# Weighted sum of the two expert outputs per token in the MoE tail: half-tile layout, stacked-identity weights, shorter output delay

A Trainium2 kernel in raw Bass, reviewed for correctness before it was run.

## The reference

~~~python
import jax
import jax.numpy as jnp
from jax import lax
import numpy as np
D_MODEL = 1024
BATCH = 1
SEQ = 2048
DEPTH = 1
DEC_BATCH = 8
DEC_SEQ = 8
PAST_LEN = 4096
PAGE_SIZE = 128
HEAD_DIM = 64
N_HEADS = D_MODEL // HEAD_DIM
SWA_HEADS = N_HEADS // 2
GDN_HEADS = N_HEADS - SWA_HEADS
SWA_KV_HEADS = 2
GQA_GROUP = SWA_HEADS // SWA_KV_HEADS
WINDOW = 128
ATTN_SCALE = HEAD_DIM ** -0.5
GDN_DK = HEAD_DIM
GDN_DV = HEAD_DIM
CONV_W = 4
GDN_CHUNK = 64
N_GROUPS = 8
EXPERTS_PER_GROUP = 8
N_EXPERTS = N_GROUPS * EXPERTS_PER_GROUP
TOP_K_IN_GROUP = 2
D_EXPERT = D_MODEL // 4
MOE_BLOCK = 128
EPS = 1e-6
SWA_Q = SWA_HEADS * HEAD_DIM
SWA_KV = SWA_KV_HEADS * HEAD_DIM
GDN_QK = GDN_HEADS * GDN_DK
GDN_V = GDN_HEADS * GDN_DV
GDN_CONV_CH = 2 * GDN_QK + GDN_V
D_MIX = SWA_Q + GDN_V
IN_SPLITS = (SWA_Q,
             SWA_Q + SWA_KV,
             SWA_Q + 2 * SWA_KV,
             SWA_Q + 2 * SWA_KV + GDN_CONV_CH,
             SWA_Q + 2 * SWA_KV + GDN_CONV_CH + GDN_V,
             SWA_Q + 2 * SWA_KV + GDN_CONV_CH + GDN_V + GDN_HEADS)
D_IN = SWA_Q + 2 * SWA_KV + GDN_CONV_CH + GDN_V + 2 * GDN_HEADS
kernel_name = 'hymba_swa_sink_gdn_hier_moe_step'
def rmsnorm(x, g):
    xf = x.astype(jnp.float32)
    y = xf * lax.rsqrt(jnp.mean(xf * xf, axis=-1, keepdims=True) + EPS)
    return (y * g.astype(jnp.float32)).astype(x.dtype)
def l2norm(x):
    return x * lax.rsqrt(jnp.sum(x * x, axis=-1, keepdims=True) + EPS)
def sink_softmax(s, sink):
    m = jnp.maximum(jnp.max(s, axis=-1, keepdims=True), sink)
    p = jnp.exp(s - m)
    return p / (jnp.sum(p, axis=-1, keepdims=True) + jnp.exp(sink - m))
def swa_prompt(q, k, v, sinks):
    B, S = q.shape[0], q.shape[1]
    nb = S // WINDOW
    qb = q.reshape(B, nb, WINDOW, SWA_KV_HEADS, GQA_GROUP, HEAD_DIM)
    kb = k.reshape(B, nb, WINDOW, SWA_KV_HEADS, HEAD_DIM)
    vb = v.reshape(B, nb, WINDOW, SWA_KV_HEADS, HEAD_DIM)
    pad = ((0, 0), (1, 0), (0, 0), (0, 0), (0, 0))
    kk = jnp.concatenate([jnp.pad(kb, pad)[:, :-1], kb], axis=2)
    vv = jnp.concatenate([jnp.pad(vb, pad)[:, :-1], vb], axis=2)
    s = jnp.einsum('bnqhgd,bnkhd->bnhgqk', qb, kk, preferred_element_type=jnp.float32) * ATTN_SCALE
    qi = WINDOW + jnp.arange(WINDOW)[:, None]
    kj = jnp.arange(2 * WINDOW)[None, :]
    band = (kj <= qi) & (qi - kj < WINDOW)
    has_prev = (jnp.arange(nb) > 0)[:, None, None] | (kj >= WINDOW)[None]
    mask = band[None] & has_prev
    s = jnp.where(mask[None, :, None, None], s, -jnp.inf)
    p = sink_softmax(s, sinks.astype(jnp.float32).reshape(SWA_KV_HEADS, GQA_GROUP, 1, 1))
    o = jnp.einsum('bnhgqk,bnkhd->bnqhgd', p.astype(vv.dtype), vv)
    return o.reshape(B, S, SWA_Q)
def swa_sample(q, k, v, k_buf, v_buf, sinks):
    Bd, T = q.shape[0], q.shape[1]
    Wb = k_buf.shape[1]
    kk = jnp.concatenate([k_buf.astype(k.dtype), k.reshape(Bd, T, SWA_KV_HEADS, HEAD_DIM)], axis=1)
    vv = jnp.concatenate([v_buf.astype(v.dtype), v.reshape(Bd, T, SWA_KV_HEADS, HEAD_DIM)], axis=1)
    qg = q.reshape(Bd, T, SWA_KV_HEADS, GQA_GROUP, HEAD_DIM)
    s = jnp.einsum('bqhgd,bkhd->bhgqk', qg, kk, preferred_element_type=jnp.float32) * ATTN_SCALE
    qpos = Wb + jnp.arange(T)[:, None]
    kpos = jnp.arange(Wb + T)[None, :]
    mask = (kpos <= qpos) & (qpos - kpos < WINDOW)
    s = jnp.where(mask, s, -jnp.inf)
    p = sink_softmax(s, sinks.astype(jnp.float32).reshape(SWA_KV_HEADS, GQA_GROUP, 1, 1))
    o = jnp.einsum('bhgqk,bkhd->bqhgd', p.astype(vv.dtype), vv)
    return o.reshape(Bd, T, SWA_Q), kk[:, -Wb:], vv[:, -Wb:]
def causal_short_conv(x_ext, w):
    T = x_ext.shape[1] - (CONV_W - 1)
    out = x_ext[:, 0:T] * w[0]
    for i in range(1, CONV_W):
        out = out + x_ext[:, i:i + T] * w[i]
    return jax.nn.silu(out)
def chunked_gated_delta(q, k, v, g, beta, S0):
    B, T, H, dk = q.shape
    dv = v.shape[-1]
    C = GDN_CHUNK
    n = -(-T // C)
    pad = n * C - T
    def blocks(x):
        x = jnp.pad(x, [(0, 0), (0, pad)] + [(0, 0)] * (x.ndim - 2))
        x = x.reshape((B, n, C) + x.shape[2:])
        return jnp.moveaxis(x, (1, 3), (0, 2))
    qc, kc, vc, bc = blocks(q), blocks(k), blocks(v), blocks(beta)
    gc = jnp.cumsum(blocks(g), axis=-1)
    causal = jnp.tril(jnp.ones((C, C), bool))
    strict = jnp.tril(jnp.ones((C, C), bool), -1)
    decay = jnp.exp(jnp.where(causal, gc[..., :, None] - gc[..., None, :], -jnp.inf))
    kb = kc * bc[..., None]
    L = jnp.where(strict, jnp.einsum('nbhcd,nbhjd->nbhcj', kb, kc) * decay, 0.0)
    A = L + jnp.eye(C, dtype=L.dtype)
    rhs = jnp.concatenate([vc * bc[..., None], kb * jnp.exp(gc)[..., None]], axis=-1)
    sol = lax.linalg.triangular_solve(A, rhs, left_side=True, lower=True, unit_diagonal=True)
    u, w = sol[..., :dv], sol[..., dv:]
    qk = jnp.einsum('nbhcd,nbhjd->nbhcj', qc, kc) * decay
    q_dec = qc * jnp.exp(gc)[..., None]
    k_dec = kc * jnp.exp(gc[..., -1:] - gc)[..., None]
    g_tot = jnp.exp(gc[..., -1])
    def step(S, xs):
        u_c, w_c, qk_c, qd_c, kd_c, gt_c = xs
        v_new = u_c - jnp.einsum('bhcd,bhdv->bhcv', w_c, S)
        o_c = jnp.einsum('bhcd,bhdv->bhcv', qd_c, S) + jnp.einsum('bhcj,bhjv->bhcv', qk_c, v_new)
        S = S * gt_c[..., None, None] + jnp.einsum('bhcd,bhcv->bhdv', kd_c, v_new)
        return S, o_c
    S_fin, o = lax.scan(step, S0, (u, w, qk, q_dec, k_dec, g_tot))
    o = jnp.moveaxis(o, (0, 2), (1, 3)).reshape(B, n * C, H, dv)[:, :T]
    return o, S_fin
def gated_deltanet(c, z, a, b, S0, A_log, dt_bias, norm_w):
    B, T = c.shape[0], c.shape[1]
    cf = c.astype(jnp.float32)
    q = l2norm(cf[..., :GDN_QK].reshape(B, T, GDN_HEADS, GDN_DK)) * (GDN_DK ** -0.5)
    k = l2norm(cf[..., GDN_QK:2 * GDN_QK].reshape(B, T, GDN_HEADS, GDN_DK))
    v = cf[..., 2 * GDN_QK:].reshape(B, T, GDN_HEADS, GDN_DV)
    beta = jax.nn.sigmoid(b.astype(jnp.float32))
    g = -jnp.exp(A_log.astype(jnp.float32)) * jax.nn.softplus(a.astype(jnp.float32) + dt_bias.astype(jnp.float32))
    o, S = chunked_gated_delta(q, k, v, g, beta, S0.astype(jnp.float32))
    o = o * lax.rsqrt(jnp.mean(o * o, axis=-1, keepdims=True) + EPS) * norm_w.astype(jnp.float32)
    o = o * jax.nn.silu(z.astype(jnp.float32).reshape(B, T, GDN_HEADS, GDN_DV))
    return o.reshape(B, T, GDN_V).astype(c.dtype), S
def routed_expert_mlps(x, expert_ids, gates, w_gate, w_up, w_down):
    N, D = x.shape
    A = expert_ids.shape[0] * expert_ids.shape[1]
    e_flat = expert_ids.reshape(A)
    tok_flat = jnp.arange(A, dtype=jnp.int32) // TOP_K_IN_GROUP
    g_flat = gates.reshape(A)
    order = jnp.argsort(e_flat)
    e_s, tok_s, g_s = e_flat[order], tok_flat[order], g_flat[order]
    counts = jnp.zeros((N_EXPERTS,), jnp.int32).at[e_flat].add(1)
    start = jnp.cumsum(counts) - counts
    padded = (counts + MOE_BLOCK - 1) // MOE_BLOCK * MOE_BLOCK
    p_end = jnp.cumsum(padded)
    dest = (p_end - padded)[e_s] + (jnp.arange(A, dtype=jnp.int32) - start[e_s])
    n_blocks = (A + N_EXPERTS * (MOE_BLOCK - 1) + MOE_BLOCK - 1) // MOE_BLOCK
    P = n_blocks * MOE_BLOCK
    tok_buf = jnp.zeros((P,), jnp.int32).at[dest].set(tok_s)
    gate_buf = jnp.zeros((P,), jnp.float32).at[dest].set(g_s)
    blk_expert = jnp.minimum(
        jnp.searchsorted(p_end, jnp.arange(n_blocks, dtype=jnp.int32) * MOE_BLOCK, side='right'),
        N_EXPERTS - 1)
    def expert_block(args):
        tb, eb = args
        xb = x[tb]
        h = jax.nn.silu(xb @ w_gate[eb]) * (xb @ w_up[eb])
        return h @ w_down[eb]
    y_buf = lax.map(expert_block, (tok_buf.reshape(n_blocks, MOE_BLOCK), blk_expert))
    y = jnp.zeros((N, D), jnp.float32).at[tok_buf].add(
        y_buf.reshape(P, D).astype(jnp.float32) * gate_buf[:, None])
    return y.astype(x.dtype)
def hierarchical_moe(x, w_rg, b_rg, w_re, b_re, w_gate, w_up, w_down):
    B, T, D = x.shape
    xt = x.reshape(B * T, D)
    xf = xt.astype(jnp.float32)
    group_p = jax.nn.softmax(xf @ w_rg.astype(jnp.float32), axis=-1)
    g_sel = jnp.argmax(group_p + b_rg.astype(jnp.float32), axis=-1)
    g_w = jnp.take_along_axis(group_p, g_sel[:, None], axis=-1)
    e_logits = (xf @ w_re.astype(jnp.float32)).reshape(B * T, N_GROUPS, EXPERTS_PER_GROUP)
    e_logits = jnp.take_along_axis(e_logits, g_sel[:, None, None], axis=1)[:, 0]
    e_p = jax.nn.softmax(e_logits, axis=-1)
    _, e_loc = lax.top_k(e_p + b_re.astype(jnp.float32)[g_sel], TOP_K_IN_GROUP)
    e_w = jnp.take_along_axis(e_p, e_loc, axis=-1)
    e_w = e_w / jnp.sum(e_w, axis=-1, keepdims=True)
    expert_ids = (g_sel[:, None] * EXPERTS_PER_GROUP + e_loc).astype(jnp.int32)
    y = routed_expert_mlps(xt, expert_ids, g_w * e_w, w_gate, w_up, w_down)
    return y.reshape(B, T, D)
def setup_inputs(seed: int = 0) -> dict:
    key = jax.random.key(seed)
    ks = jax.random.split(key, 24)
    f32 = jnp.float32
    w_buf = min(WINDOW, PAST_LEN)
    def nrm(k, shape, s):
        return jax.random.normal(k, shape, f32) * s
    dt = jnp.exp(jax.random.uniform(ks[10], (DEPTH, GDN_HEADS), f32, np.log(1e-3), np.log(1e-1)))
    return {
        'x_prompt': nrm(ks[0], (BATCH, SEQ, D_MODEL), 1.0),
        'x_sample': nrm(ks[1], (DEC_BATCH, DEC_SEQ, D_MODEL), 1.0),
        'cache_swa_k': nrm(ks[2], (DEPTH, DEC_BATCH, w_buf, SWA_KV_HEADS, HEAD_DIM), 1.0),
        'cache_swa_v': nrm(ks[3], (DEPTH, DEC_BATCH, w_buf, SWA_KV_HEADS, HEAD_DIM), 1.0),
        'state_gdn_conv': nrm(ks[4], (DEPTH, DEC_BATCH, CONV_W - 1, GDN_CONV_CH), 1.0),
        'state_gdn': nrm(ks[5], (DEPTH, DEC_BATCH, GDN_HEADS, GDN_DK, GDN_DV), 0.1),
        'norm_mix': 1.0 + nrm(ks[6], (DEPTH, D_MODEL), 0.02),
        'w_in': nrm(ks[7], (DEPTH, D_MODEL, D_IN), D_MODEL ** -0.5),
        'swa_sinks': nrm(ks[8], (DEPTH, SWA_HEADS), 0.5),
        'gdn_conv_w': nrm(ks[9], (DEPTH, CONV_W, GDN_CONV_CH), 0.5),
        'gdn_A_log': jnp.log(jax.random.uniform(ks[11], (DEPTH, GDN_HEADS), f32, 1.0, 16.0)),
        'gdn_dt_bias': dt + jnp.log(-jnp.expm1(-dt)),
        'gdn_norm_w': 1.0 + nrm(ks[12], (DEPTH, GDN_DV), 0.02),
        'w_out': nrm(ks[13], (DEPTH, D_MIX, D_MODEL), D_MIX ** -0.5),
        'norm_ffn': 1.0 + nrm(ks[14], (DEPTH, D_MODEL), 0.02),
        'w_router_group': nrm(ks[15], (DEPTH, D_MODEL, N_GROUPS), D_MODEL ** -0.5),
        'b_router_group': nrm(ks[16], (DEPTH, N_GROUPS), 0.01),
        'w_router_expert': nrm(ks[17], (DEPTH, D_MODEL, N_EXPERTS), D_MODEL ** -0.5),
        'b_router_expert': nrm(ks[18], (DEPTH, N_GROUPS, EXPERTS_PER_GROUP), 0.01),
        'w_exp_gate': nrm(ks[19], (DEPTH, N_EXPERTS, D_MODEL, D_EXPERT), D_MODEL ** -0.5),
        'w_exp_up': nrm(ks[20], (DEPTH, N_EXPERTS, D_MODEL, D_EXPERT), D_MODEL ** -0.5),
        'w_exp_down': nrm(ks[21], (DEPTH, N_EXPERTS, D_EXPERT, D_MODEL), D_EXPERT ** -0.5),
        'norm_final': 1.0 + nrm(ks[22], (D_MODEL,), 0.02),
    }
def reference(x_prompt, x_sample, cache_swa_k, cache_swa_v, state_gdn_conv, state_gdn,
              norm_mix, w_in, swa_sinks, gdn_conv_w, gdn_A_log, gdn_dt_bias, gdn_norm_w, w_out,
              norm_ffn, w_router_group, b_router_group, w_router_expert, b_router_expert,
              w_exp_gate, w_exp_up, w_exp_down, norm_final):
    hp, hs = x_prompt, x_sample
    Bp = x_prompt.shape[0]
    kp_l, vp_l, ks_l, vs_l, cp_l, cs_l, sp_l, ss_l = [], [], [], [], [], [], [], []
    for l in range(DEPTH):
        u_p = rmsnorm(hp, norm_mix[l]) @ w_in[l]
        u_s = rmsnorm(hs, norm_mix[l]) @ w_in[l]
        q_p, k_p, v_p, c_p, z_p, a_p, b_p = jnp.split(u_p, IN_SPLITS, axis=-1)
        q_s, k_s, v_s, c_s, z_s, a_s, b_s = jnp.split(u_s, IN_SPLITS, axis=-1)
        o_swa_p = swa_prompt(q_p, k_p, v_p, swa_sinks[l])
        kp_l.append(k_p.reshape(Bp, -1, SWA_KV_HEADS, HEAD_DIM)[:, -WINDOW:])
        vp_l.append(v_p.reshape(Bp, -1, SWA_KV_HEADS, HEAD_DIM)[:, -WINDOW:])
        o_swa_s, kbuf_s, vbuf_s = swa_sample(q_s, k_s, v_s, cache_swa_k[l], cache_swa_v[l], swa_sinks[l])
        ks_l.append(kbuf_s)
        vs_l.append(vbuf_s)
        ext_p = jnp.concatenate([jnp.zeros((Bp, CONV_W - 1, GDN_CONV_CH), c_p.dtype), c_p], axis=1)
        ext_s = jnp.concatenate([state_gdn_conv[l].astype(c_s.dtype), c_s], axis=1)
        cp_l.append(ext_p[:, -(CONV_W - 1):])
        cs_l.append(ext_s[:, -(CONV_W - 1):])
        S0_p = jnp.zeros((Bp, GDN_HEADS, GDN_DK, GDN_DV), jnp.float32)
        o_gdn_p, S_p = gated_deltanet(causal_short_conv(ext_p, gdn_conv_w[l]), z_p, a_p, b_p, S0_p,
                                      gdn_A_log[l], gdn_dt_bias[l], gdn_norm_w[l])
        o_gdn_s, S_s = gated_deltanet(causal_short_conv(ext_s, gdn_conv_w[l]), z_s, a_s, b_s, state_gdn[l],
                                      gdn_A_log[l], gdn_dt_bias[l], gdn_norm_w[l])
        sp_l.append(S_p.astype(state_gdn.dtype))
        ss_l.append(S_s.astype(state_gdn.dtype))
        hp = hp + jnp.concatenate([o_swa_p, o_gdn_p], axis=-1) @ w_out[l]
        hs = hs + jnp.concatenate([o_swa_s, o_gdn_s], axis=-1) @ w_out[l]
        hp = hp + hierarchical_moe(rmsnorm(hp, norm_ffn[l]), w_router_group[l], b_router_group[l],
                                   w_router_expert[l], b_router_expert[l],
                                   w_exp_gate[l], w_exp_up[l], w_exp_down[l])
        hs = hs + hierarchical_moe(rmsnorm(hs, norm_ffn[l]), w_router_group[l], b_router_group[l],
                                   w_router_expert[l], b_router_expert[l],
                                   w_exp_gate[l], w_exp_up[l], w_exp_down[l])
    y_prompt = rmsnorm(hp, norm_final)
    y_sample = rmsnorm(hs, norm_final)
    new_swa_k_prompt = jnp.stack(kp_l, axis=0)
    new_swa_v_prompt = jnp.stack(vp_l, axis=0)
    new_swa_k_sample = jnp.stack(ks_l, axis=0)
    new_swa_v_sample = jnp.stack(vs_l, axis=0)
    new_conv_prompt = jnp.stack(cp_l, axis=0)
    new_conv_sample = jnp.stack(cs_l, axis=0)
    new_gdn_prompt = jnp.stack(sp_l, axis=0)
    new_gdn_sample = jnp.stack(ss_l, axis=0)
    return (y_prompt, y_sample, new_swa_k_prompt, new_swa_v_prompt, new_swa_k_sample, new_swa_v_sample,
            new_conv_prompt, new_conv_sample, new_gdn_prompt, new_gdn_sample)
_drawn_inputs = setup_inputs
def setup_inputs(seed=0):
    import zlib
    import numpy as np
    out = dict(_drawn_inputs(seed))
    spreads = {}
    factors = {'swa_sinks': 8.0, 'norm_ffn': 2.826, 'norm_final': 2.824}
    for name, (base, spread) in spreads.items():
        noise = np.random.default_rng([zlib.crc32(name.encode()), seed]).standard_normal(out[name].shape)
        drawn = base * np.exp(spread * noise) if base else spread * noise
        out[name] = jnp.asarray(drawn.astype(out[name].dtype))
    for name, factor in factors.items():
        out[name] = (out[name] * factor).astype(out[name].dtype)
    return out
~~~

## The kernel before

This version passed the check below.

Parts that the change does not touch are left out, as marked.

~~~python
import math
from contextlib import ExitStack
import numpy as np
import concourse.bass as bass
from concourse import mybir
F32 = mybir.dt.float32
I32 = mybir.dt.int32
U32 = mybir.dt.uint32
ALU = mybir.AluOpType
ACT = mybir.ActivationFunctionType
AX = mybir.AxisListType.X
P = 128
D = 1024
SEQ = 2048
NT = SEQ // P
ABSENT = 1 << 20
DB, DT = 8, 8
NS = DB * DT
NTOK = SEQ + NS
TILES = NT + 1
H = 8
HD = 64
KVH = 2
W = 128
CW = 4
CC = 3 * H * HD
QKV = H * HD + 2 * KVH * HD
ZAB = H * HD + 2 * H
DIN = QKV + CC + ZAB
KC = D // P
NG, EPG = 8, 8
NE = NG * EPG
NR = NG + NE
DE = D // 4
EPS = 1e-6
ATT = HD ** -0.5
SLEVELS = [2, 4]
SAMPLES = 5
STEPS = [2, 4, 8, 16]
BL = 32
PLACES = TILES
SPILL = 48
HOMES = TILES * P
GROUPS = [(0, 5), (5, 10), (10, 13), (13, 17)]
WHOLE = float(3 << 22)
NEG = -1e30
def constants():
# ... lines 48 to 78 left out
    c["qscale"] = np.tile(np.where(np.arange(2 * H) < H, HD ** -0.5, 1.0), (P, 1))
# ... lines 80 to 88 left out
    c["route"] = np.concatenate([
        np.tile(NG - np.arange(NG), (P, 1)), np.full((P, NG), -1.0), rowid.reshape(P, -1), np.tile(room - 1, (P, 1)),
        (i < NS)[:, None], np.tile(room, (P, 1)), np.tile(i, (P, 1)), np.tile(P * np.arange(1, PLACES), (P, 1)),
# ... lines 92 to 94 left out
CONST_SHAPES = {k: v.shape for k, v in constants().items()}
ROUTE = {}
# ... lines 97 to 99 left out
ROUTE_MIX = ROUTE["live"].stop
ROUTE_ALL = ROUTE["place0"].stop
class Chain:
    def __init__(self, eng, sem):
        self.eng, self.sem, self.base, self.n = eng, sem, 0, 0
    def at(self, base):
        self.base, self.n = base, 0
    def __call__(self, ins):
        self.n += 1
        ins.then_inc(self.sem, 1)
        self.eng.wait_ge(self.sem, self.base + self.n)
class Phase(ExitStack):
    def __init__(self, nc, prefix):
        super().__init__()
        self.nc, self.prefix, self.sems = nc, prefix, []
    def sb(self, name, shape, dt=F32):
        return self.enter_context(self.nc.sbuf_tensor(self.prefix + name, shape, dt))
    def psum(self, shape, name="ps"):
        return self.enter_context(self.nc.psum_tensor(self.prefix + name, shape, F32))
    def sem(self, name):
        self.sems.append(self.enter_context(self.nc.semaphore(self.prefix + name)))
# ... lines 121 to 150 left out
class Count:
# ... lines 152 to 154 left out
    def after(self, eng, t, k=None):
        if t >= 0:
            here = self.short if t == SAMPLES else self.n
            lost = self.n - self.short if t > SAMPLES else 0
            eng.wait_ge(self.sem, self.n * t - lost + (here if k is None else min(k, here)))
def project_in(nc, A, S, room_out):
    WK, WC, WZ, WV = H * HD, H * HD + KVH * HD, H * HD + KVH * HD + CC, 2 * H * HD + KVH * HD + CC
    WAB = WV + KVH * HD
    ST, SN = 4, SEQ // 4
    WINDOWS = (4, 0, 1, 2, 3)
    JOBS = [("conv", c) for c in (4, 5, 6, 7, 0, 1, 2, 3, 8, 9, 10, 11)] + [("values", k) for k in range(4)]
    JOBS += [("window", m) for m in WINDOWS] + [("gate", k) for k in range(4)]
    NJ = len(JOBS)
    TURN_AT, SQUARE_AT, NORM_AT = {2: 0, 4: 1, 6: 2, 8: 3}, {0: 0, 2: 1, 4: 2, 6: 3}, {1: 0, 3: 1, 5: 2, 7: 3}
    SQUARES = {2: (0,), 3: (1,), 4: (2,), 5: (3,), 8: (4, 5), 9: (6, 7)}
    SUMS_AT, KEEP_AT, SCALE_AT = {7: 1, 11: 0}, 11, 17
    STORE_AT = {18: (0, 1), 19: (2, 3)}
    ROOTS = {11: (0,), 12: (1,), 16: (2, 3)}
    BACKS = {17 + k: (k,) for k in range(8)}
    LAST_BACKS = {17 + k: (2 * k, 2 * k + 1) for k in range(4)}
    SAMPLE_AT, LAST_AT = {3: 0, 4: 1, 5: 2}, 18
    TURNED_AT, CONV_AT, SAMPLE_SUMS_AT, WIDE_AT, SAMPLE_BACK_AT = {6: 0, 7: 1, 8: 2}, 9, 11, 12, 16
    SPREAD_AT, SAMPLE_SCALE_AT, MIXED_AT = 15, 14, 17
    LAST_VALUES, FIRST_WINDOW = JOBS.index(("values", 3)), JOBS.index(("window", WINDOWS[0]))
    BACK_BANK = [7, 4, 5]
    LATER = [("gate", k) for k in range(4)]
# ... lines 181 to 184 left out
    ORDER = [job_at(s, n)[0] for s in range(ST) for n in range(NJ) if job_at(s, n)[0]]
    ON_ACT = [k in ("conv", "values") for k in ORDER]
# ... lines 187 to 191 left out
    with Phase(nc, "p1_") as ctx:
# ... lines 193 to 238 left out
        TH = TILES * H
# ... lines 240 to 258 left out
        LOADS = [(WC + 512, 512), (WC, 512), (WC + 1024, 512), (WV, 144), (0, 640), (WZ, 512)]
        SOURCE = {0: 0, WC: QKV, WC + 512: QKV + 512, WC + 1024: QKV + 1024, WZ: QKV + CC}
        w_loaded = {at: sem(f"w{at}_in") for at, _ in LOADS}
        PIECES = [(0, H * HD, "qkv", 0), (WK, WC, "qkv", WK), (WC, WZ, "conv", 0), (WZ, WV, "z", 0),
                  (WV, WAB, "qkv", WC)]
        MOVES = sum(max(lo, 512 * g) < min(hi, 512 * (g + 1)) for g in range(6) for lo, hi, _, _ in PIECES)
# ... lines 265 to 282 left out
        def _(sp):
# ... lines 284 to 291 left out
            sp.dma_start(gain[:], A["norm_mix"].to_broadcast([P, D])).then_inc(on["consts_in"], 16)
            sp.dma_start(ident[:], A["c_ident"]).then_inc(on["consts_in"], 16)
            load_x(2)
            load_x(3)
# ... lines 296 to 480 left out
        def _(act):
# ... lines 482 to 508 left out
            def tanh(q, c):
                summed_taps.after(act, q)
                silu_done.after(act, q - 2)
                nc.scalar.activation(th[q % 2][:], y[:, c, :], ACT.Tanh, scale=0.5).then_inc(tanh_done.sem, 1)
            def square_y(s, i, c):
                silu_done.after(act, 12 * s + i)
# ... lines 515 to 548 left out
            def sample_tanh():
                act.wait_ge(on["s_summed"], 1)
                nc.scalar.activation(s_tmp, s_y, ACT.Tanh, scale=0.5).then_inc(on["s_tanh"], 1)
            def sample_squares():
                act.wait_ge(on["s_silu"], 1)
# ... lines 554 to 565 left out
            for s in range(ST):
                for n in range(NJ + 1):
# ... lines 568 to 613 left out
                    if s == ST - 1 and n == FIRST_WINDOW + 1:
                        act.wait_ge(on["gates_in"], 32)
                        nc.scalar.activation(log_rate[:], log_rate[:], ACT.Exp).then_inc(on["rate_ready"], 1)
                        act.wait_ge(on["abs_ready"], 1)
                        nc.scalar.activation(eg, eg, ACT.Exp, scale=-1.0).then_inc(on["exps_ready"], 1)
                        act.wait_ge(on["exps_ready"], 1)
                        nc.scalar.activation(eg, eg, ACT.Ln, bias=1.0).then_inc(on["log_ready"], 1)
                    if s == ST - 1 and n == FIRST_WINDOW + 2:
                        act.wait_ge(on["soft_ready"], 1)
                        nc.scalar.activation(gb[:, :, H:2 * H], eg[:, :, H:], ACT.Exp, scale=-1.0).then_inc(on["gb_ready"], 1)
        @block.vector
        def _(dve):
# ... lines 626 to 659 left out
            def gate(t, job):
                acc_done.after(dve, job)
                dve.wait_ge(z_out[t % 2], 16 * (t // 2))
                nc.vector.tensor_copy(zst[t % 2][:], ps[:, job % 4, :]).then_inc(freed_vec.sem, 1)
            def scale(s, u):
                (keys_spread if u else queries_spread).after(dve, s)
                for c in range(4):
# ... lines 667 to 780 left out
        def _(pe):
# ... lines 782 to 897 left out
            pe.wait_ge(on["w_conv_in"], 16)
            tr(ps[:, 6, 0:CW * CC // P], taps_in, ident[0:CW * CC // P, 0:CW * CC // P]).then_inc(on["taps_turned"], 1)
            for s in range(ST):
                xt_vec.after(pe, 4 * s + 3)
# ... lines 902 to 1047 left out
def mix_prompt(nc, A, S, O, K):
    GH, KV = H * HD, KVH * HD
    NL = len(STEPS)
    NQ, SI = NT + 1, SAMPLES
    with Phase(nc, "p3_") as ctx:
# ... lines 1053 to 1123 left out
        GROUP_AT, EXPERTS_AT, PLACE_AT = {8: 0, 11: 1, 14: 2}, {9: 0, 12: 1, 15: 2}, {10: 0, 13: 1, 16: 2}
        SEND_AT = {10: (0, 0, 5), 11: (0, 5, 10), 13: (1, 0, 5), 14: (1, 5, 10), 16: (2, 0, 6)}
        def lg_of(t):
            return lg[:, t % 10, :]
        GATE_BANK = [7, 6, 5, 4]
# ... lines 1129 to 1157 left out
        FIRST = [(upto, A["c_upto"]), (after, A["c_after"]), (ones, A["c_ones"]), (ident, A["c_ident"])]
        SECOND = [(half, A["c_half"]), (blocks, A["c_blocks"].rearrange("p (l e) -> p l e", l=NL + 2))]
        THIRD = [(band0, A["c_band0"]), (band, A["c_band"]),
# ... lines 1161 to 1163 left out
        WEIGHTS = [(w_out[v * HD:(v + 1) * HD, 2 * a:2 * a + 2],
# ... lines 1165 to 1170 left out
        FIRST_IN, SECOND_IN, THIRD_IN, WEIGHTS_IN = (16 * len(x) for x in (FIRST, SECOND, THIRD, WEIGHTS))
        SMALL_S = [(s_upto, A["c_s_upto"]), (s_after, A["c_s_after"]), (own_seq, A["c_s_own"]),
# ... lines 1173 to 1177 left out
        SAMPLES_IN = 16 * len(SMALL_S)
        COPIES = []
# ... lines 1180 to 1289 left out
        def _(pool):
# ... lines 1291 to 1360 left out
            def place_rows(g):
# ... lines 1362 to 1364 left out
                own(nc.gpsimd.tensor_tensor(rank[:, 0:c.n + 1, :], rank[:, 0:c.n + 1, :], bc(base, [P, c.n + 1, NE], 1), ALU.add))
                own(nc.gpsimd.tensor_copy(K["base"][:], rank[:, c.n, :]))
                own(nc.gpsimd.tensor_tensor(c.chosen, c.chosen, bc(rank[:, 0:c.n, :], [P, c.n, 2, NE], 2), ALU.mult))
                size = NE
# ... lines 1369 to 1409 left out
        def _(act):
# ... lines 1411 to 1482 left out
            def gate_tanh(t):
                b = t % 2
                act.wait_ge(z_in[b], use(t))
                zs_ready.after(act, t - 1)
                nc.scalar.activation(th[:], zs[b][:], ACT.Tanh, scale=0.5).then_inc(th_ready.sem, 1)
            def turned_probabilities(t, n):
                if t == SI:
# ... lines 1490 to 1528 left out
            def logits(t):
# ... lines 1530 to 1532 left out
                if t == SI - 3:
                    nc.scalar.activation(es[:], ps[:, 2, P:P + 2 * H], ACT.Exp)
                    for a in two:
                        hp = slice(a * HD, (a + 1) * HD)
                        ins = nc.scalar.activation(s_gt[hp], ps[hp, 2, 2 * P:2 * P + DB * H].rearrange(
                            "p (b m a) -> p a m b", b=DB, a=2)[:, a], ACT.Exp)
# ... lines 1539 to 1549 left out
            def sample_products():
                act.wait_ge(on["s_products"], 1)
                oss_ready.after(act, SI - 1)
                for a in two:
                    hp = slice(a * HD, (a + 1) * HD)
                    ins = nc.scalar.copy(s_prod[hp].rearrange("p c m t -> p (c m t)"), ps[hp, 4 + a, :])
                ins.then_inc(on["s_prod_ready"], 1)
# ... lines 1557 to 1622 left out
        def _(dve):
# ... lines 1624 to 1678 left out
            def sample_terms():
                b = SI % 2
                scale = bc(es[0:NS, 0:H], [NS, H, HD], 2)
                dve.wait_ge(on["s_exps"], 1)
                qs_done.after(dve, SI)
                v_done.after(dve, SI - 1)
                tt(r[0:NS], ps[0:NS, 4, :].rearrange("p (h d) -> p h d", h=H), scale, ALU.mult).then_inc(on["r_own"], 1)
                mix_ready.after(dve, SI - 1)
                tt(o[0:NS], ps[0:NS, 5, :].rearrange("p (h d) -> p h d", h=H), scale, ALU.mult).then_inc(qs_read.sem, 1)
                dve.wait_ge(kv_in[b], use(SI))
                dve.wait_ge(on["r_own"], SI + 1)
# ... lines 1690 to 1699 left out
            def state_terms(t):
# ... lines 1701 to 1703 left out
                ksqs = ps[:, 4:6, :].rearrange("p a (c m d) -> p a c m d", c=2, m=4)
                scale = bc(e_up[:, data(t), :].rearrange("p (m a) -> p a m", a=2), [P, 2, 4, HD], 3)
                qs_done.after(dve, t)
                v_done.after(dve, t - 1)
                tt(odd_even(r[:]), ksqs[:, :, 0], scale, ALU.mult).then_inc(on["r_own"], 1)
                mix_ready.after(dve, t - 1)
                tt(odd_even(o[:]), ksqs[:, :, 1], scale, ALU.mult).then_inc(qs_read.sem, 1)
                dve.wait_ge(kv_in[b], use(t))
                dve.wait_ge(on["r_own"], t + 1)
# ... lines 1713 to 1778 left out
            def denominators(t):
                p_ready.after(dve, t)
                pn_ready.after(dve, t - 1)
                some = slice(0, 4 if t == SI else H)
                tt(den8[:, some], sum8[:, some], sm8[:, some], ALU.add).then_inc(on["den_own"], 1)
                dve.wait_ge(on["den_own"], t + 1)
# ... lines 1785 to 1811 left out
            def layer_sum(t, n):
                cols = slice(512 * n, 512 * (n + 1))
                x_in.after(dve, t)
                h_out.after(dve, t - 2)
# ... lines 1816 to 1876 left out
            for g in two:
                heads = slice(4 * g, 4 * g + 4)
                nc.vector.tensor_copy(sinks[:, heads].rearrange("p (a j) -> p a j", a=2),
                                      sinks_in[:, heads].rearrange("p (j a) -> p a j", a=2)).then_inc(on["sinks_own"], 1)
# ... lines 1881 to 1965 left out
        def _(pe):
            mm, tr = nc.tensor.matmul, nc.tensor.transpose
            def pair_sums(t):
# ... lines 1969 to 1978 left out
                for k in range(4):
                    for n in two:
                        row = n * HD + 4 * data(t) + k
                        ins = mm(ps[:, 2 + n, k * P:(k + 1) * P], ident[half_of(n), row:row + 1].to_broadcast([HD, P]),
                                 g_rows[half_of(n), :], start=True, stop=True)
                ins.then_inc(dsum_done.sem, 1)
# ... lines 1985 to 2060 left out
            def turn_products():
                pe.wait_ge(on["s_prod_ready"], 1)
                for c in two:
                    for m in range(4):
                        ins = tr(ps[0:NS, 4 + c, m * P:(m + 1) * P], s_prod[:, c, m, :], ident[:])
                ins.then_inc(qs_done.sem, 1)
            def sample_kdv(m):
# ... lines 2068 to 2077 left out
            def new_values(t, part):
                b = t % 2
                top, low = slice(0, HD), slice(HD, P)
                if part == 0:
                    invt_ready.after(pe, t)
# ... lines 2083 to 2088 left out
                for k in range(H):
                    cols = slice(k * HD, (k + 1) * HD)
                    if part == 0:
                        ins = mm(ps[top, 4, cols], invt[b][top, k, :], r[top, k, :], start=True, stop=True)
# ... lines 2093 to 2137 left out
            def turn_probabilities(t, n):
                if t == SI:
# ... lines 2140 to 2146 left out
                    for k in range(4):
                        if n == 0:
                            ins = tr(ps[:, 7, k * P:(k + 1) * P], s_s[:, k, 0:W], ident[:])
                        else:
                            ins = tr(ps[0:NS, 4, k * P:(k + 1) * P], s_s[:, k, W:], ident[:])
                    ins.then_inc(pt_turned.sem, 1)
                    return
# ... lines 2154 to 2163 left out
                for c in two:
                    for j in two:
                        at = c * 256 + j * P
                        ins = tr(ps[:, PT_BANK[n], at:at + P], s[:, 4 * v + 2 * a + j, c * P:(c + 1) * P], ident[:])
                ins.then_inc(pt_turned.sem, 1)
            def window_output(t):
# ... lines 2170 to 2187 left out
            def turn_mix(t):
# ... lines 2189 to 2191 left out
                for c in range(4):
                    ins = tr(ps[:, 6, c * P:(c + 1) * P], mix[:, c * P:(c + 1) * P], ident[:])
                ins.then_inc(mixt_turned.sem, 1)
            def project(t, piece):
# ... lines 2196 to 2212 left out
            def turn_hn(t):
# ... lines 2214 to 2219 left out
                for a in two:
                    for c in range(4):
                        ins = tr(ps[:, 2 + a, c * P:(c + 1) * P], hn[:, 4 * a + c, :], ident[:])
                    ins.then_inc(hnt_turned.sem, 1)
            def logits(t):
# ... lines 2225 to 2228 left out
                if t == SI - 3:
                    pe.wait_ge(on["g_own_ready"], 1)
                    mm(ps[:, 2, P:P + H], s_upto[:], gates[:, NT, 0:H], start=True, stop=True)
                    mm(ps[:, 2, P + H:P + 2 * H], s_after[:], gates[:, NT, 0:H], start=True, stop=False)
                    mm(ps[:, 2, P + H:P + 2 * H], ident[:], gates[:, NT, 2 * H:], start=False, stop=True)
                    ins = mm(ps[:, 2, 2 * P:2 * P + DB * H], ones[0:NS, :], g_own[:].rearrange("p b h -> p (b h)"),
                             start=True, stop=True)
# ... lines 2236 to 2358 left out
PT_BANK = [5, 7, 4, 7]
# ... lines 2360 to 2365 left out
def moe(nc, A, S, O, K):
    T, E = TILES, EPG
    FC = DE // P
    R = 4
    LAST = GROUPS[3]
    SLOTS = NE + SPILL
# ... lines 2372 to 2374 left out
    with Phase(nc, "p5_") as ctx:
# ... lines 2376 to 2385 left out
        x_arena, y_rows = K["room"][:, 0:R * D + 2 * D], K["room"][:, R * D + 2 * D:]
        y_arena = sb("y_arena", [P, 6 * DE])
        h_all = sb("h_all", [P, T, D])
        def cut(arena, at, shape):
            size = math.prod(shape)
            ap = arena[:, at:at + size]
            if len(shape) == 2:
                return ap.rearrange("p (a b) -> p a b", a=shape[0])
            if len(shape) == 3:
                return ap.rearrange("p (a b c) -> p a b c", a=shape[0], b=shape[1])
            return ap
        GU, DN = 2 * KC * DE, FC * D
        w_gu = [cut(w_arena, b * (GU + DN), (2, KC, DE)) for b in ring]
        w_dn = [cut(w_arena, b * (GU + DN) + GU, (FC, D)) for b in ring]
        x = [cut(x_arena, b * D, (D,)) for b in ring]
        xt = [cut(x_arena, (R + b) * D, (KC, P)) for b in two]
        y = [cut(y_rows, b * D, (D,)) for b in two]
        th = [cut(y_arena, b * DE, (DE,)) for b in two]
        mid = [cut(y_arena, (2 + b) * DE, (DE,)) for b in two]
        midt = [cut(y_arena, (4 + b) * DE, (FC, P)) for b in two]
        CB, OB = 8, 8
        BEHIND = 4
        kept = range(BEHIND + 1)
        pair = [cut(w_arena, 2 * c * D, (2, D)) for c in range(CB)]
        ya = [[pair[c][:, k, :] for c in range(CB)] for k in range(2)]
        out = [cut(w_arena, (2 * CB + c) * D, (D,)) for c in range(OB)]
        n3 = LAST[1] - LAST[0]
        ident, w = K["ident"], K["w"]
        work = h_all[:].rearrange("p t d -> p (t d)")
        upto, ones, route = work[:, 6 * D:6 * D + P], work[:, 6 * D + P:6 * D + 2 * P], work[:, 7 * D:7 * D + ROUTE_ALL]
        last = Choice(n3, work[:, 0:288], work[:, 288:292], work[:, 292:328], work[:, 328:340], work[:, 340:468], work[:, 468:596],
                   work[:, 596:1108], work[:, 1108:1428], K["bias"][:], K["route"][:])
        rank = cut(work, 1428, (n3 + 1, NE))
        at_lane, at_block = cut(work, 1748, (n3, 2, P)), cut(work, 2772, (n3, 2, NE))
        picked = cut(work, 3284, (n3, 2, NE))
        lists = work[0:NE, 3796:3796 + P]
        place_f, room_f, lane_f = (cut(work, 3924 + 2 * n3 * k, (n3, 2)) for k in range(3))
        listed, none, token = (cut(work, 3948 + k * NE, (NE,)) for k in range(3))
        over = cut(work, 4140, (NE, PLACES - 1))
        extra, upto0, upto1, under = (cut(work, 5164 + k * NE, (NE,)) for k in range(4))
        cum = [upto0, upto1]
        who, gone, count_f, spare_c = (work[:, 5420 + k:5421 + k] for k in range(4))
        def const(name):
            return route[:, ROUTE[name]]
        place_i = sb("place_i", [P, n3, 2], I32)
        owner_c, total_c = sb("owner_c", [P, 2], I32), sb("total_c", [P, 1], I32)
        owner = sb("owner", [1, 2 * SPILL + 1], I32)
        homes = sb("homes", [P, SLOTS], I32)
        slots = K["lg"][:].rearrange("p t n -> p (t n)")[:, 0:4 * (NE + R)].rearrange("p (g e) -> p g e", g=4)
        sel = cut(work, 9 * D, (4, 4, 32))
        slot_all = sb("slot", [P, R, 4], I32)
        slot = [slot_all[:, b, :] for b in ring]
        raw = [sb(f"raw{b}", [P, 5]) for b in ring]
        home_f, token_f, none_f = sb("home_f", [P, 1]), sb("token_f", [P, 4]), sb("none_f", [P, 4])
        spare = sb("spare", [P, 3])
        home = [sb(f"home{b}", [P, 1], I32) for b in two]
        gain = cut(y_arena, 0, (D,))
        diag = [[cut(y_arena, D + (2 * b + k) * P, (P,)) for k in range(2)] for b in two]
        half = sb("half", [P, 2 * H])
        ss, ms, rs = ([K["base"][:, at + c:at + c + 1] for c in kept] for at in (NE // 2 + 8, NE // 2 + 16, NE // 2 + 24))
        ps = ctx.psum([P, 8, 512])
        gate_in, up_in, down_in = ([sem(f"{n}{b}_in") for b in ring] for n in ("gate", "up", "down"))
        x_in = [sem(f"x{b}_in") for b in ring]
        slot_ready = signal("slot_ready", 1, 4)
        raw_in = [sem(f"raw{b}_in") for b in ring]
        step_own, homes_own = signal("step_own", 11, 4), signal("homes_own", 1, 4)
        y_out = [sem(f"y{b}_out") for b in two]
        home_ready = signal("home_ready", 1, 2)
        xt_ready = signal("xt_ready", 1, 4)
        gu_done, th_ready, mid_own, mid_ready = (signal(n, 1, 4) for n in ("gu_done", "th_ready", "mid_own", "mid_ready"))
        midt_ready, down_done = signal("midt_ready", 1, 4), signal("down_done", 2, 4)
        y_vec, y_act = signal("y_vec", 1, 2), signal("y_act", 1, 2)
        gathered = [sem(f"gathered{c}") for c in range(CB)]
        stored = [sem(f"stored{c}") for c in range(OB)]
        block = ctx.block()
# ... lines 2461 to 2466 left out
        def _(sp):
# ... lines 2468 to 2477 left out
                for t, (src, arrived) in enumerate(((wg, gate_in), (wu, up_in))):
                    sp.dma_start(w_gu[b][:, t].rearrange("p c f -> p (c f)"),
                                 src[bass.ds(e, 1)].rearrange("o (p c) f -> p (o c f)", p=P)).then_inc(arrived[b], 16)
                sp.wait_ge(down_done.sem, down_done.back(j, R))
                sp.dma_start(w_dn[b].rearrange("p c f -> p (c f)"),
                             wd[bass.ds(e, 1)].rearrange("o (p c) f -> p (o c f)", p=P)).then_inc(down_in[b], 16)
            for b in ring:
                if b == 3:
                    for n in two:
                        sp.wait_ge(x_in[n], 64)
                load_weights(b, b, b)
            for j in range(R, 3 * R):
                load_weights(j, j, j % R)
            sp.wait_ge(K["ids_out"], 16 * 2 * TILES)
            sp.wait_ge(on["owner_ready"], 1)
            h_flat = h_all[:].rearrange("p t d -> p (t d)")
            with sp.Fori(3 * R, NE - R, R) as i:
                for b in ring:
                    load_weights(i + b, i + b, b)
                sp.dma_start(h_flat[:, bass.ds(i * (D // R) + (-3 * D), D)], S["h"][bass.ds(i * (P // R) + (-3 * P), P)]
                             ).then_inc(on["h_in"], 16)
            end = last_ring(sp)
            with sp.Fori(NE - 2 * R, end, R) as i:
                for b in ring:
                    e = sp.value_load(owner[0:1, bass.ds(2 * (i + (b + 2 * R - NE)), 1)], min_val=0, max_val=NE - 1)
                    q = sp.value_load(owner[0:1, bass.ds(2 * (i + (b + 2 * R - NE)) + 1, 1)], min_val=0, max_val=NE * PLACES)
                    sp.wait_ge(homes_own.sem, homes_own.back(i + (b + 2 * R - NE), R))
                    with nc.allow_non_contiguous_dma(reason="one row to columns"):
                        sp.dma_start(raw[b][:, 0:1], S["ids"][bass.ds(q, 1)].rearrange("o c -> c o")).then_inc(raw_in[b], 16)
                        for k in range(4):
                            sp.dma_start(raw[b][32 * k:32 * k + 32, 1:5],
                                         S["ids"][bass.ds(q, 1)].rearrange("o (g b) -> b (o g)", g=4)).then_inc(raw_in[b], 16)
                    load_weights(i + (b + R), e, b)
            early = NE // R - 4
            sp.dma_start(h_all[:, early:NT, :], S["h"][early * P:SEQ].rearrange("(n p) d -> p n d", p=P)).then_inc(on["h_in"], 16)
            sp.dma_start(h_all[0:NS, NT, :], S["h"][SEQ:NTOK]).then_inc(on["h_in"], 16)
            sp.wait_ge(on["experts_stored"], 1)
            def fetch(t):
                r, c = n_rows(t), t % CB
                if t >= CB:
                    sp.wait_ge(on["weighted"], t - CB + 1)
                sp.dma_start(pair[c][0:r], S["y"][0:2 * HOMES].rearrange("(k t p) d -> t p k d", k=2, p=P)[t][0:r]
                             ).then_inc(gathered[c], 16)
            for t in two:
                fetch(t)
            sp.dma_start(gain, A["norm_final"].unsqueeze(0).to_broadcast([P, D])).then_inc(on["tail_in"], 16)
            for t in range(2, CB):
                fetch(t)
            def store(t):
                sp.wait_ge(on["out_ready"], t + 1)
                sp.dma_start(rows(yp, t) if t < NT else ys, out[t % OB][0:n_rows(t)]).then_inc(stored[t % OB], 16)
            for t in range(T + BEHIND):
                if t + CB < T:
                    fetch(t + CB)
                if t >= BEHIND:
                    store(t - BEHIND)
            for c in range(OB):
                sp.wait_ge(stored[c], 16 * len(range(c, T, OB)))
        @block.gpsimd
        def _(pool):
# ... lines 2538 to 2550 left out
            def gather_listed(j, b, arrived):
# ... lines 2552 to 2560 left out
                ts(none_f[:], quad, 0.0, None, ALU.is_equal).then_inc(step_own.sem, 1)
                ts(token_f[:], quad, HOMES + 1.0, -4.0 * HOMES, ALU.is_ge, ALU.mult).then_inc(step_own.sem, 1)
                step(3)
                tt(home_f[:], home_f[:], spare[:, 0:1], ALU.mult).then_inc(step_own.sem, 1)
# ... lines 2565 to 2587 left out
            def send(b):
                pool.indirect_dma_start(out=S["y"], out_offset=bass.IndirectOffsetOnAxis(ap=home[b][:, 0:1], axis=0),
                                        in_=y[b], in_offset=None, bounds_check=2 * HOMES + P - 1, oob_is_err=False
                                        ).then_inc(y_out[b], 16)
            pool.wait_ge(on["spare_in"], 16)
# ... lines 2593 to 2638 left out
        def _(act):
# ... lines 2640 to 2645 left out
            def gate(j, b):
                act.wait_ge(gu_done.sem, gu_done.all(j))
                act.wait_ge(mid_ready.sem, mid_ready.back(j, 2))
                nc.scalar.activation(th[b], ps[:, 2 + b, 0:DE], ACT.Tanh, scale=0.5).then_inc(th_ready.sem, 1)
            def evacuate_y(j, b, sent):
                act.wait_ge(down_done.sem, down_done.all(j))
# ... lines 2652 to 2663 left out
            blocks(0, 1)
            with act.Fori(R, NE - R, R) as i:
                blocks(i)
            end = last_ring(act)
            with act.Fori(NE - R, end + R, R) as i:
                blocks(i)
            evacuate_y(end + (R - 1), 1, end * 8 + 8 * R)
            for b in two:
                act.wait_ge(y_out[b], end * 8 + (8 * R + 16))
            apart(act, on["owner_in"], 48)
            act.sem_inc(on["experts_stored"], 1)
            def weights(t):
                n = t if t < SAMPLES else SAMPLES if t == NT else t + 1
                if t >= 2:
                    act.wait_ge(on["weighted"], t - 1)
                for k in range(2):
                    nc.scalar.activation(diag[t % 2][k], ident[:], ACT.Copy, scale=w[:, n, k:k + 1]).then_inc(on["diag_ready"], 1)
            for t in two:
                weights(t)
            for t in range(T):
                c = t % len(kept)
                if t + 2 < T:
                    weights(t + 2)
                act.wait_ge(on["summed"], t + 1)
                if t >= len(kept):
                    act.wait_ge(on["rs_ready"], t - len(kept) + 1)
                if t:
                    act.wait_ge(on["squared"], t)
                r = n_rows(t)
                nc.scalar.activation(y[0][0:r], out[t % OB][0:r], ACT.Square, accum_out=ss[c][0:r]).then_inc(on["squared"], 1)
        @block.vector
        def _(dve):
# ... lines 2696 to 2709 left out
            dve.wait_ge(on["route_in"], 16)
            own(tt(K["base"][:], K["base"][:], const("room"), ALU.subtract))
            nc.vector.tensor_copy(spare_c, const("spare")).then_inc(on["both_ready"], 1)
            rowid = const("rowid").rearrange("p (t k) -> p t k", k=2)[:, LAST[0]:LAST[1], :]
            own(tt(at_block, last.chosen, bc(rowid, [P, n3, 2, NE], 3), ALU.mult))
            nc.vector.tensor_copy(sel, ident[:].rearrange("p (g b) -> p g b", g=4).unsqueeze(2).to_broadcast([P, 4, 4, 32])
                                  ).then_inc(on["sel_ready"], 1)
            dve.wait_ge(on["counted"], 1)
            own(tt(rank, ps[:, 3, 0:(n3 + 1) * NE].rearrange("p (t e) -> p t e", e=NE), bc(K["base"][:], [P, n3 + 1, NE], 1), ALU.add))
            own(tt(picked, last.chosen, bc(rank[:, 0:n3, :], [P, n3, 2, NE], 2), ALU.mult))
            own(red(lane_f, picked, AX, ALU.add))
# ... lines 2721 to 2729 left out
            own(nc.vector.tensor_scalar(none, listed, 0.0, spare[:, 1:2], ALU.is_equal, ALU.mult))
            own(nc.vector.tensor_scalar(token, listed, HOMES + 1.0, -4.0 * HOMES, ALU.is_ge, ALU.mult))
            own(nc.vector.scalar_tensor_tensor(token, listed, 4.0, token, ALU.mult, ALU.add))
            nc.vector.scalar_tensor_tensor(token, token, -4.0, none, ALU.add, ALU.add).then_inc(on["token_ready"], 1)
# ... lines 2734 to 2801 left out
                    if n < ahead:
                        turn_x(j + 2, b, (n + 2) % R, 16 * i + (64 if n < 2 else 128))
            turn_x(0, 0, 0, 64)
            turn_x(1, 1, 1, 64)
            gate(0, 0)
            turn_mid(0, 0)
            turn_x(2, 0, 2, 64)
            blocks(0, 1)
            with dve.Fori(R, NE - 2 * R, R) as i:
                blocks(i)
            end = last_ring(dve)
            with dve.Fori(NE - 2 * R, end, R) as i:
                blocks(i)
            blocks(end, 0, 2)
            evacuate_y(end + (R - 1), 1, end * 8 + 8 * R)
            dve.wait_ge(on["h_in"], 16 * (NE // R - 2))
            def add(t):
                o, r, at = t % OB, n_rows(t), 2 * (t % 4)
                dve.wait_ge(on["weighted"], t + 1)
                if t >= OB:
                    dve.wait_ge(stored[o], 16 * (t // OB))
                tt(out[o][0:r], ps[0:r, at:at + 2, :].rearrange("p a n -> p (a n)"), h_all[0:r, t, :], ALU.add
                   ).then_inc(on["summed"], 1)
            def scale(t):
                c, o, r = t % len(kept), t % OB, n_rows(t)
                dve.wait_ge(on["rs_ready"], t + 1)
                nc.vector.scalar_tensor_tensor(out[o][0:r], out[o][0:r], rs[c][0:r], gain[0:r], ALU.mult, ALU.mult
                                               ).then_inc(on["out_ready"], 1)
            for t in range(T):
                add(t)
                if t == BEHIND:
                    dve.wait_ge(on["tail_in"], 32)
                if t >= BEHIND:
                    scale(t - BEHIND)
            for t in range(T - BEHIND, T):
                scale(t)
        @block.tensor
        def _(pe):
# ... lines 2840 to 2844 left out
            pe.wait_ge(on["lists_in"], 16)
            mm(ps[:, 7, 0:NE], lists, ident[0:NE, 0:NE], start=True, stop=False)
            pe.wait_ge(on["at_ready"], 1)
            for n in range(n3):
# ... lines 2849 to 2877 left out
            gate_up(0, 0, 0, 16)
            blocks(0, 1)
            with pe.Fori(R, NE - R, R) as i:
                blocks(i)
            end = last_ring(pe)
            with pe.Fori(NE - R, end + R, R) as i:
                blocks(i)
            pe.wait_ge(mid_ready.sem, mid_ready.all(end + (R - 1)))
            for c in range(FC):
                t = tr(ps[:, 7, c * P:(c + 1) * P], mid[1].rearrange("p (f c) -> p c f", c=FC)[:, c], ident[:])
            t.then_inc(on["mid_turned"], 1)
            down(end + (R - 1), 1, R - 1, end * 4 + 4 * R)
            def weigh(t):
                c, r, at = t % CB, n_rows(t), 2 * (t % 4)
                pe.wait_ge(on["diag_ready"], 2 * t + 2)
                pe.wait_ge(gathered[c], 16 * (t // CB + 1))
                if t >= 4:
                    pe.wait_ge(on["summed"], t - 3)
                for n in two:
                    for k in range(2):
                        ins = mm(ps[0:r, at + n, :], diag[t % 2][k][0:r, 0:r], ya[k][c][0:r, n * 512:(n + 1) * 512],
                                 start=(k == 0), stop=(k == 1))
                ins.then_inc(on["weighted"], 1)
            for t in range(T):
                weigh(t)
def scratch(nc):
    def dram(name, shape, dt=F32):
        return nc.dram_tensor("s_" + name, shape, dt).ap()
    return {
        "qkv": dram("qkv", (TILES * P, QKV)),
        "kq": dram("kq", (P, H // 2, 2, NTOK)),
        "kv": dram("kv", (NTOK, 2 * H * HD)),
        "kct": dram("kct", (P, DB * W)),
        "aq_s": dram("aq_s", (P, 4 * NS)),
        "ak_s": dram("ak_s", (P, NS)),
        "aq": dram("aq", (P, 4, SEQ)),
        "ak": dram("ak", (2, P, W + SEQ)),
# ... lines 2915 to 2924 left out
        "ids": dram("ids", (NE * PLACES + 1, P)),
        "y": dram("y", (2 * HOMES + P, D)),
    }
def build(nc, A, O):
    S = scratch(nc)
    with Phase(nc, "k_") as keep:
        room = keep.sb("room", [P, KC * D])
        project_in(nc, A, S, room)
        K = {"room": room, "ident": keep.sb("ident", [P, P])}
        K["lg"] = keep.sb("lg", [P, 10, NR])
        K["w"] = keep.sb("w", [P, TILES, 2])
        K["base"] = keep.sb("base", [P, NE])
        K["bias"], K["route"] = keep.sb("bias", [P, NR]), keep.sb("route", [P, ROUTE_MIX])
        K["ids_out"] = keep.sem("ids_out")
        mix_prompt(nc, A, S, O, K)
        moe(nc, A, S, O, K)
_INS = ["x_prompt", "x_sample", "cache_swa_k", "cache_swa_v", "state_gdn_conv", "state_gdn", "norm_mix", "w_in",
# ... lines 2942 to 2944 left out
_OUTS = {"y_prompt": (1, SEQ, D), "y_sample": (DB, DT, D),
# ... lines 2946 to 2949 left out
def kernel(**inputs):
# ... lines 2951 to 2958 left out
    for name, a in named.items():
        arrays[f"in_{name}"] = a
        A[name] = nc.dram_tensor(f"in_{name}", a.shape, mybir.dt.from_np(a.dtype), kind="ExternalInput").ap()
    for name, shape in _OUTS.items():
        O[name] = nc.dram_tensor(f"out_{name}", shape, F32, kind="ExternalOutput").ap()
# ... lines 2964 to 2967 left out
~~~

## The change

The tail adds each token's two gated expert rows to the residual. The new layout puts both choices of 64 tokens on the 128 partitions, so one matmul with a `[128, 64]` weight matrix replaces an accumulating pair of diagonal matmuls. The weight matrix is a stacked identity, `lanes`, scaled per partition by `w_pair`, which is the gate table rearranged through a half-swapped copy `w_other` made by DMA during the expert loop. The delay between summing a tile and scaling it falls from four tiles to two.

~~~diff
--- before.py
+++ after.py
@@ -2403,12 +2403,11 @@
         th = [cut(y_arena, b * DE, (DE,)) for b in two]
         mid = [cut(y_arena, (2 + b) * DE, (DE,)) for b in two]
         midt = [cut(y_arena, (4 + b) * DE, (FC, P)) for b in two]
         CB, OB = 8, 8
-        BEHIND = 4
+        BEHIND = 2
         kept = range(BEHIND + 1)
         pair = [cut(w_arena, 2 * c * D, (2, D)) for c in range(CB)]
-        ya = [[pair[c][:, k, :] for c in range(CB)] for k in range(2)]
         out = [cut(w_arena, (2 * CB + c) * D, (D,)) for c in range(OB)]
         n3 = LAST[1] - LAST[0]
         ident, w = K["ident"], K["w"]
         work = h_all[:].rearrange("p t d -> p (t d)")
@@ -2439,9 +2438,12 @@
         home_f, token_f, none_f = sb("home_f", [P, 1]), sb("token_f", [P, 4]), sb("none_f", [P, 4])
         spare = sb("spare", [P, 3])
         home = [sb(f"home{b}", [P, 1], I32) for b in two]
         gain = cut(y_arena, 0, (D,))
-        diag = [[cut(y_arena, D + (2 * b + k) * P, (P,)) for k in range(2)] for b in two]
+        diag = [cut(y_arena, D + 2 * HD * b, (2, HD)) for b in two]
+        lanes = cut(y_arena, D + 4 * HD, (HD,))
+        w_pair = cut(y_arena, D + 5 * HD, (T, 2))
+        w_other = cut(K["base"][:], 0, (T, 2))
         half = sb("half", [P, 2 * H])
         ss, ms, rs = ([K["base"][:, at + c:at + c + 1] for c in kept] for at in (NE // 2 + 8, NE // 2 + 16, NE // 2 + 24))
         ps = ctx.psum([P, 8, 512])
         gate_in, up_in, down_in = ([sem(f"{n}{b}_in") for b in ring] for n in ("gate", "up", "down"))
@@ -2489,8 +2491,11 @@
             for j in range(R, 3 * R):
                 load_weights(j, j, j % R)
             sp.wait_ge(K["ids_out"], 16 * 2 * TILES)
             sp.wait_ge(on["owner_ready"], 1)
+            for a in two:
+                sp.dma_start(w_other[a * HD:(a + 1) * HD].rearrange("p t k -> p (t k)"),
+                             w[(1 - a) * HD:(2 - a) * HD].rearrange("p t k -> p (t k)")).then_inc(on["w_turned"], 16)
             h_flat = h_all[:].rearrange("p t d -> p (t d)")
             with sp.Fori(3 * R, NE - R, R) as i:
                 for b in ring:
                     load_weights(i + b, i + b, b)
@@ -2515,10 +2520,12 @@
             def fetch(t):
                 r, c = n_rows(t), t % CB
                 if t >= CB:
                     sp.wait_ge(on["weighted"], t - CB + 1)
-                sp.dma_start(pair[c][0:r], S["y"][0:2 * HOMES].rearrange("(k t p) d -> t p k d", k=2, p=P)[t][0:r]
-                             ).then_inc(gathered[c], 16)
+                halves = r // HD
+                for a in range(halves):
+                    sp.dma_start(pair[c][:, a], S["y"][0:2 * HOMES].rearrange("(k t a p) d -> t a k p d", k=2, a=2, p=HD)[t, a]
+                                 ).then_inc(gathered[c], 16)
             for t in two:
                 fetch(t)
             sp.dma_start(gain, A["norm_final"].unsqueeze(0).to_broadcast([P, D])).then_inc(on["tail_in"], 16)
             for t in range(2, CB):
@@ -2675,10 +2682,12 @@
             def weights(t):
                 n = t if t < SAMPLES else SAMPLES if t == NT else t + 1
                 if t >= 2:
                     act.wait_ge(on["weighted"], t - 1)
-                for k in range(2):
-                    nc.scalar.activation(diag[t % 2][k], ident[:], ACT.Copy, scale=w[:, n, k:k + 1]).then_inc(on["diag_ready"], 1)
+                for a in two:
+                    nc.scalar.activation(diag[t % 2][:, a], lanes, ACT.Copy, scale=w_pair[:, n, a:a + 1]).then_inc(on["diag_ready"], 1)
+            act.wait_ge(on["lanes_ready"], 1)
+            act.wait_ge(on["w_paired"], 4)
             for t in two:
                 weights(t)
             for t in range(T):
                 c = t % len(kept)
@@ -2813,8 +2822,15 @@
             with dve.Fori(NE - 2 * R, end, R) as i:
                 blocks(i)
             blocks(end, 0, 2)
             evacuate_y(end + (R - 1), 1, end * 8 + 8 * R)
+            dve.wait_ge(on["experts_stored"], 1)
+            tt(lanes, ident[:, 0:HD], ident[:, HD:], ALU.add).then_inc(on["lanes_ready"], 1)
+            dve.wait_ge(on["w_turned"], 32)
+            for k in two:
+                here = slice(k * HD, (k + 1) * HD)
+                nc.vector.tensor_copy(w_pair[here, :, k], w[here, :, k]).then_inc(on["w_paired"], 1)
+                nc.vector.tensor_copy(w_pair[here, :, 1 - k], w_other[here, :, k]).then_inc(on["w_paired"], 1)
             dve.wait_ge(on["h_in"], 16 * (NE // R - 2))
             def add(t):
                 o, r, at = t % OB, n_rows(t), 2 * (t % 4)
                 dve.wait_ge(on["weighted"], t + 1)
@@ -2889,15 +2905,15 @@
             down(end + (R - 1), 1, R - 1, end * 4 + 4 * R)
             def weigh(t):
                 c, r, at = t % CB, n_rows(t), 2 * (t % 4)
                 pe.wait_ge(on["diag_ready"], 2 * t + 2)
-                pe.wait_ge(gathered[c], 16 * (t // CB + 1))
+                pe.wait_ge(gathered[c], 32 * (t // CB) + 16 * (r // HD))
                 if t >= 4:
                     pe.wait_ge(on["summed"], t - 3)
                 for n in two:
-                    for k in range(2):
-                        ins = mm(ps[0:r, at + n, :], diag[t % 2][k][0:r, 0:r], ya[k][c][0:r, n * 512:(n + 1) * 512],
-                                 start=(k == 0), stop=(k == 1))
+                    for a in range(r // HD):
+                        ins = mm(ps[a * HD:(a + 1) * HD, at + n, :], diag[t % 2][:, a], pair[c][:, a, n * 512:(n + 1) * 512],
+                                 start=True, stop=True)
                 ins.then_inc(on["weighted"], 1)
             for t in range(T):
                 weigh(t)
 def scratch(nc):
~~~

## The check

The check is the build for the chip, then a run in the instruction-level simulator with its race detector on. The run must end, and the outputs must be finite and agree with the reference within bounds. The ways it can end:

A. it passes
B. a data race: two accesses to the same memory (SBUF, PSUM or DRAM) that nothing orders, a PSUM bank conflict among them
C. a semaphore race: a wait that different increments can meet, or an increment or clear that is not ordered with a wait and can change what the wait sees
D. deadlock or hang: instructions wait on each other for ever, whether the build finds the cycle, the simulator stops, or the run times out
E. NaN or inf turns up in an output or on the way
F. wrong values: finite, but they differ from the reference by more than the check allows
G. a read of memory that was never written or still holds another tile's data, or an access out of bounds
H. the build refuses the kernel: no space, an operand or instruction that the hardware rules do not allow, or a check of the builder such as low-precision accumulation
I. the chip stops the program with an error

## The review, before the run

**Index algebra.** `fetch` places y row `k*HOMES + t*128 + a*64 + p` on partition `k*64+p` of `pair[c][:, a]`. The matmul therefore needs `w_pair[k*64+p, n, a] = w[a*64+p, n, k]`.
- For a = k the code copies `w[here, :, k]`, which is that value.
- For a = 1-k it copies `w_other[here, :, k]`. `w_other` half k holds `w` half 1-k, so this is also right.
- `lanes` sums the two 64-column halves of `ident`, giving a one at column p for both k.

**Sample tile.** r = 64, so only a = 0 is fetched and multiplied. All 128 partitions of `pair[0][:, 0]` are filled, and their weights come from `w[0:64]`. The a = 1 diagonal is computed but not used. The old code also read all 128 rows of `w` here, so no new unwritten read appears.

**Space.** In `y_arena` (1536 columns):
- `gain` 0–1023, `diag` 1024–1279, `lanes` 1280–1343, `w_pair` 1344–1377.

In `K["base"]` (64 columns):
- `w_other` 0–33.
- `ss`, `ms`, `rs` start at 40, 48 and 56 with three columns each, so they do not overlap it.

**Reuse of `y_arena`.** `lanes` and `w_pair` lie over `midt[1]`. DVE first waits `on["experts_stored"]`, which ACT raises after the last `y_out`. That is downstream of the last `down` matmul. ACT waits `lanes_ready` 1 and `w_paired` 4, and DVE makes exactly one and four increments.

**Counts.**
- `w_turned`: two DMAs, 32, and the wait is 32.
- `gathered[0]`: 32 (t=0), 64 (t=8), 80 (t=16). The wait `32 * (t // CB) + 16 * (r // HD)` gives the same numbers.
- Both halves of a fetch share a semaphore, but the wait needs their full sum. The next fetch into the slot waits on `weighted`, so no partial sum can satisfy it.
- `diag_ready` still rises by two per tile.

**PSUM.** The halves write partitions 0–63 and 64–127 of one bank. `start=True` clears by bank and quadrant (the Trainium skill, PSUM page), so neither half disturbs the other. Each output is a single complete matmul. Bank reuse after four tiles is held by `summed`. K=128, M=64 with output at partition 64 is a legal column tile.

**Delay of two.** `kept` has three entries. `scale(t-3)` precedes `add(t)` in DVE order, and `squared` follows `summed`, so `rs[c]` keeps the protection it had with five. ACT waits `rs_ready` t-2 before reusing `ss[c]`. `store(t-2)` needs `add(t)`, whose data were fetched eight trips earlier. There is no cycle: ACT raises `experts_stored` before it waits on DVE.

**Doubtful places.**
1. In the new `fetch`, the destination is `[128, 1024]` and the source `[2, 64, 1024]`. Element count and order agree and each row is 4096 contiguous bytes. The partition step is only in dim 0 on the SBUF side. A builder that demands equal shapes would refuse it. The hardware description takes each side's slowest dimension separately (the Trainium skill, DMA page). On that rule the leading 2 limits the transfer to two engines, which costs speed and not correctness.
2. The visible read of `K["base"]` for `rank` is inside the `own` chain. The SP loop also reloads `work` after the same wait, so routing should be finished by then. The write of the last group's `w` is in lines not shown. If it comes after that signal, this is a race.
3. The new `on[...]` names have no visible declaration. That is fine if `on` creates semaphores on demand, as the unchanged setup suggests.

Least trust goes to the fetch DMA's unequal shapes, then to the early read of `w`.

Numerics: the same two fp32 products per element plus exact zeros, so no tolerance concern.

Chances: A 64, B 9, C 3, D 3, E 2, F 4, G 2, H 12, I 1.

Forecast: A

## The result

The version passed the check. It also gave the right result on a Trainium2 chip.

## Which parts matter

Each of these was run through the same check:

- the change without its part at lines 2493 to 2520 (from `h_flat = h_all[:].rearrange("p t d -> p (t d)")`) of the kernel before: deadlocked ("DeadlockException: Deadlock detected! / simulate(): machine quiescent with 31 timeline(s) still parked — deadlock: /   core 0 I-17578: parked on SemWait { wait: SyncWait { sync_type: semaphore, id: 160, ant_name: Some("p5_weighted"), wait_mode: sem_ge_imm, wait_value: Some(1), wait_reg: None }, receive_overhead_ns: 0 }")
- the change without its part at lines 2817 to 2817 (from `dve.wait_ge(on["h_in"], 16 * (NE // R - 2))`) of the kernel before: deadlocked ("DeadlockException: Deadlock detected! / simulate(): machine quiescent with 20 timeline(s) still parked — deadlock: /   core 0 I-17588: parked on SemWait { wait: SyncWait { sync_type: semaphore, id: 161, ant_name: Some("p5_weighted"), wait_mode: sem_ge_imm, wait_value: Some(1), wait_reg: None }, receive_overhead_ns: 0 }")

## Why

**The gate table on the right partitions.** The matmul needs `w_pair[k*64+p, n, a] = w[a*64+p, n, k]`. Where a equals k, source and destination are on the same partitions, so `tensor_copy(w_pair[here, :, k], w[here, :, k])` does it. Where a differs from k, the value must cross 64 partitions. The DMA pair into `w_other` does that, after which `w_pair[here, :, 1 - k]` is again a same-partition copy. Using k where `1 - k` stands would put the other half's gates in column k and leave column 1 - k with old `midt[1]` data, so the weights would be wrong (not run).

**The DMA handshake.** `w_turned` gets 16 from each of two DMAs, and DVE waits for 32. The run without the part at lines 2493 to 2520 lacks these DMAs and has the old `fetch`.
- DVE raises `lanes_ready`, then stops at `dve.wait_ge(on["w_turned"], 32)`.
- ACT passes `lanes_ready` and stops at `w_paired` 4, before any `weights`.
- PE stops in `weigh(0)` at `diag_ready` 2.
- SP has issued fetches 0 to 7, which have no wait of their own, and stops in `fetch(8)` on `weighted` >= 8 - 8 + 1 = 1.

The printed wait on `p5_weighted` for 1 fits SP there. The same wait in DVE's `add(0)` and ACT's `weights(2)` comes later than where those engines stand. The old `fetch` would also give `gathered[0]` only 16 against a wait of 32, so a second block lay behind the first. The run does not separate the two.

**The DVE part.** Without the part at line 2817, ACT stops at `lanes_ready` 1. DVE goes on to `add(0)` and SP to `fetch(8)`, and both wait for `weighted` 1. The printed line fits either. These two runs show that the removed parts are needed; they do not separate the single signals, and they say nothing of the values.

**Fetch counts.** Slot 0 serves tiles 0, 8 and 16. The sums after them are 32, 64 and 80, and `32 * (t // CB) + 16 * (r // HD)` gives the same numbers. Keeping the old wait of 16 for tile 0 could pass with neither half complete. A plain 32 per tile would ask for 96 at tile 16, which never comes. Both slips are not run. Refill is held by `sp.wait_ge(on["weighted"], t - CB + 1)`.

**Two halves in one bank.** Each output is one complete matmul. By the Trainium skill, PSUM page, `start=True` clears the bank's `has_written` bits only in the quadrants written: 0 and 1 for a = 0, 2 and 3 for a = 1.

**Reused memory.** `w_other` takes columns 0 to 33 of `K["base"]`, and `ss`, `ms`, `rs` begin at 40. `lanes` and `w_pair` lie over `midt[1]` and are written after `dve.wait_ge(on["experts_stored"], 1)`. ACT raises that signal after both `y_out` waits, so after the last `down`.

**Delay of two.** `kept` has three entries. `scale(t-3)` stands before `add(t)` on DVE, and the square of tile t waits for `add(t)`, so the new `rs` value cannot precede the old one's use. ACT waits `rs_ready` t-2 before it writes `ss[c]` again.

**Not settled.** The visible lines do not place the last writes of `w` and the last reads of `K["base"]` before `owner_ready`. The clean race check is the evidence that they are ordered. No run isolates the delay of two, the new matmuls or the `experts_stored` wait.

## On a chip

The pass leaves open how the new fetch DMAs spread over the DMA engines: by the DMA rule that the review cites, a leading source dimension of 2 would give at most two engines if the instruction carries it so, and no timing is shown. For the values nothing is left open on the shown input, since the chip run gave the right result.

## The review in hindsight

The forecast was right. The deciding steps were the element-wise identity for `w_pair` and the counts "32 (t=0), 64 (t=8), 80 (t=16)", each compared with the new wait. The check of `kept` against the order of `scale(t-3)` and `add(t)` supported the shorter delay from visible code, though the lines that compute `rs` are left out.

The place given least trust, a `[128, 1024]` destination against a `[2, 64, 1024]` source, turned out to be accepted by the builder and moved in the expected order. The early read of `w` was rightly left as an open point, because its order rests on lines left out; the race check then found nothing. The handshakes counted as matching, `w_turned` 32, `lanes_ready` 1 and `w_paired` 4, are each waited for by the code as printed. The two runs without their producers deadlocked, though the first also had the old `fetch` and its smaller counts.

## What to carry to other kernels

When one DMA is split into several that share a semaphore, recount every wait on it with the real number of pieces, the short last tile included: here 32, 64 and 80. When a change adds a producer stage for a table, follow the signal through every engine, since leaving out either producer part here stopped the whole tail. When a matmul is split over partition halves of one PSUM bank, check that the halves fall in different 32-partition quadrants, because on trn2 `start=True` clears the `has_written` bits by bank and quadrant, which matters once a half accumulates over several matmuls.
